# A change to a kernel

A Trainium2 kernel in raw Bass. Each change is traced through the code before it is run; then its result is given, and at the end why.

## The inputs

From the reference program:

~~~python
D_MODEL = 1024
BATCH = 1
SEQ = 256
DEPTH = 1
R_HEADS = 8
R_HEAD_DIM = 64
R_WIDTH = R_HEADS * R_HEAD_DIM
DECAY_LORA = 64
ICLR_LORA = 64
GATE_LORA = 160
LNX_EPS = 64e-5
R_COLS = 3 * R_WIDTH + DECAY_LORA + ICLR_LORA + GATE_LORA
N_Q_HEADS = 8
N_KV_HEADS = 2
GQA = N_Q_HEADS // N_KV_HEADS
HEAD_DIM = 64
N_WIDTH = N_Q_HEADS * HEAD_DIM
KV_WIDTH = N_KV_HEADS * HEAD_DIM
N_COLS = N_WIDTH + 6 * KV_WIDTH + 3 * N_Q_HEADS
CMP_BLOCK = 32
CMP_STRIDE = 16
CMP_HIDDEN = 256
SEL_BLOCK = 64
SEL_TOPK = 16
WINDOW = 512
Q_BLOCK = 128
ROPE_THETA = 500000.0
ROT_DIM = HEAD_DIM // 4
IN_COLS = R_COLS + N_COLS
MIX_WIDTH = R_WIDTH + N_WIDTH
D_FF = ((8 * D_MODEL + 3 * 256 - 1) // (3 * 256)) * 256
NORM_EPS = 1e-6
MASK = -1e30
FORCE = 1e6
DEPTH_2 = 2
CTX_LEN = 256
GRID_W = 64
N_MOD = 9
D_FF_2 = 2816
EPS = 1e-6
NEG_INF = -1e30
NA_HEADS = 4
NA_WIN_H_MAX = 8
NA_WIN_W = 16
NA_QCB = 16
NA_KCB = 32
NA_WIDTH = NA_HEADS * HEAD_DIM
POOL_WINDOWS = (2, 4, 8, 16)
POOL_GROUPS = 4
def setup_inputs(seed=0):
    out = dict(first_inputs(seed))
    for name, value in second_inputs(seed + 1).items():
        if name != "x":
            out[name + "_2"] = value
    return out
def setup_inputs(seed=0):
    import zlib
    import numpy as np
    out = dict(_drawn_inputs(seed))
    spreads = {}
    factors = {'norm_mix': 3.406,
     'w2': 3.703,
     'a0': 3.51,
     'k_k': 3.157,
     'lnx_w': 6.706,
     'lnx_b': 8.0,
     'pe_k': 8.0,
     'bk1': 8.0,
     'pe_v': 2.952,
     'bv1': 8.0,
     'norm_ffn': 3.924,
     'na_rpb_2': 8.0,
     'q_norm_g_2': 8.0,
     'k_norm_g_2': 8.0}
    for name, (base, spread) in spreads.items():
        noise = np.random.default_rng([zlib.crc32(name.encode()), seed]).standard_normal(out[name].shape)
        drawn = base * np.exp(spread * noise) if base else spread * noise
        out[name] = __import__('jax').numpy.asarray(drawn.astype(out[name].dtype))
    for name, factor in factors.items():
        out[name] = (out[name] * factor).astype(out[name].dtype)
    return out
~~~

## The kernel

This version passes the check below. Parts that the changes do not touch are left out, as marked.

~~~python
from contextlib import ExitStack
import math
import numpy as np
import concourse.bass as bass
from concourse import mybir
F32 = mybir.dt.float32
F32R = mybir.dt.float32r
I32 = mybir.dt.int32
ALU = mybir.AluOpType
ACT = mybir.ActivationFunctionType
AX_X = mybir.AxisListType.X
P = 128
D = 1024
KT = D // P
S = 256
T2 = 2 * S
FF = 2816
FT = FF // P
FH = FT // 2
R_COLS, N_COLS = 1824, 1304
LAYERS = 2
N_MOD = 9
HD = 64
# ... lines 24 to 29 left out
CH = KT * 2 * P
# ... lines 31 to 39 left out
    at, n = {}, 0
    for name, w in names:
        at[name] = (n, w)
        n += w
    return at, n
def const_array():
    at, n = const_layout()
# ... lines 47 to 103 left out
    for g, w in enumerate((2, 4, 8, 16)):
        lo = np.clip(t - w // 2, 0, S)
        hi = np.clip(t - w // 2 + w, 0, S)
# ... lines 107 to 115 left out
def vec_layout():
    names = [("norm_mix", 8), ("norm_ffn", 8), ("norm_final", 8), ("final_g", 8), ("norm_g", 48),
             ("mu", 15), ("w0", 4), ("a0", 4), ("k_k", 4), ("k_a", 4), ("r_k", 4), ("lnx_w", 4), ("lnx_b", 4),
             ("pe_k", 16), ("pe_v", 16), ("bk1", 2), ("bv1", 2), ("b_ada", 144), ("pool_scale", 4),
             ("q_g", 2), ("k_g", 2), ("c", 16)]
    at, n = {}, 0
    for name, w in names:
        at[name] = (n, w)
# ... lines 124 to 126 left out
VAT, VN = vec_layout()
# ... lines 128 to 131 left out
def one(ap):
    return ap.unsqueeze(1)
def wait(eng, sem, v):
    if not isinstance(v, int) or v > 0:
        eng.wait_ge(sem, v)
def chunk_loop(eng, base, n, body, lead=0, unroll=False):
# ... lines 138 to 141 left out
    if rest > 1:
        with eng.Fori(0, rest) as r:
# ... lines 144 to 149 left out
ADA = N_MOD * KT // 2
BATCHES = [(4, 5, 3), (9, 8, 3), (17, 3, 7)]
# ... lines 152 to 158 stand in the diff
    for first, n, _ in BATCHES:
        a, end = first, first + n
# ... lines 161 to 169 left out
class Product:
    def __init__(self, base, raw0, name, n, kt, mt, tokens, kind, first=0, tile0=0, ada=0, ada_at=(), inner=(0, 0)):
        self.base, self.name, self.n, self.kt, self.mt = base, name, n, kt, mt
        self.tokens, self.kind, self.first = tokens, kind, first
        self.ahead = None
        self.norm = None
# ... lines 176 to 181 stand in the diff
        self.raw0 = raw0
    def ada(self, k):
        return self.ada0 + self.ada_at.index(k)
    def place(self, k):
        return self.raw0 + k + sum(a <= k for a in self.ada_at) + (self.inner[1] if k >= self.inner[0] else 0)
    def loaded(self, k, r=0, back=0):
        x = self.place(k) - back
        return x // RING + r, x % RING
def plan():
    out = []
    n_ada = [0]
    def add(name, n, kt, mt, tokens, kind, first=0, tile0=0, ada_at=(), ):
        base = out[-1].end if out else 0
        raw0 = out[-1].raw0 + out[-1].n + len(out[-1].ada_at) + out[-1].inner[1] if out else 0
        if name == "w_out":
            raw0 += EARLY - AHEAD
            n_ada[0] = EARLY
        out.append(Product(base, raw0, name, n, kt, mt, tokens, kind, first, tile0, n_ada[0], tuple(ada_at),
                           INNER.get(name, (0, 0)) if first == 0 else (0, 0)))
        n_ada[0] += len(ada_at) + out[-1].inner[1]
    def add_gu(name, tokens, half, ada_at=()):
        head = RING if ada_at and half == 0 else 0
        if head:
            add(name, head, KT, 2, tokens, "gu")
        add(name, FH - head, KT, 2, tokens, "gu", half * FH + head, head, ada_at)
    add("w_in", 12, KT, 2, S, "proj1", ada_at=AHEAD_AT)
    add("w_tail", 1, KT, 1, S, "tail1")
    add("w_out", 4, KT, 2, S, "res")
    for half in range(2):
        add_gu("w_gu", S, half)
# ... lines 212 to 224 stand in the diff
        if a.kind != "tail1":
            a.ahead = b
# ... lines 227 to 231 left out
    for p, n in zip(gus, ["ffn", "0.0", "0.2", "1.0", "1.2"]):
        p.norm = n
    for p, n in zip(projs, ["0.1", "1.1"]):
        p.norm = n
    for p, n in zip(downs, ["0.0", "0.1", "1.0", "1.1", "final2"]):
        p.squares = n
# ... lines 238 to 243 stand in the diff
        if pr.name == "w_out":
            out += [(pr.base, a) for a in range(AHEAD, EARLY)]
        for k in range(pr.n):
            if k in pr.ada_at:
                out.append((pr.base + k, pr.ada(k)))
# ... lines 249 to 252 left out
def program(nc, dram, out):
    ctx = ExitStack()
    cursor = [16512]
    def place(name, shape, dt, off=None):
        n = int(np.prod(shape[1:])) * 4
        if off is None:
            off = cursor[0]
            cursor[0] += (n + 31) // 32 * 32
        return nc.alloc_sbuf_tensor_at(name, shape, dt, offset=off)
    def sem(name):
        return ctx.enter_context(nc.semaphore(name))
# ... lines 264 to 268 left out
    ff_hi = place("ff_hi", [P, FH, T2], F32R)
    ff_lo = place("ff_lo", [P, FH, T2], F32R)
    raw = [place(f"raw{i}", [P, CH], F32) for i in range(RING)]
# ... lines 272 to 275 left out
    vecs = place("vecs_sb", [P, VN], F32)
    at_mats = cursor[0]
    mats = place("mats_sb", [P, MN], F32)
    mod = place("mod", [P, LAYERS, N_MOD * KT, 2], F32)
    mod_tiles = mod[:].rearrange("p l j w -> p (l j) w")
    gmod = place("gmod", [P, LAYERS, 3, KT, 2], F32)
    half_gate = place("half_gate", [P, LAYERS, 2, KT, 2], F32)
    silu_c = place("silu_c", [P, KT, 32], F32)
# ... lines 284 to 305 left out
    psum = ctx.enter_context(nc.psum_tensor("ps", [P, 8, 512], F32))
    ps = [psum[:, i, :] for i in range(8)]
    def con(name, lo=0, hi=None):
        o, w = CAT[name]
        return consts[:, o + lo:o + (w if hi is None else hi)]
    def vcol(name, i=0, n=1, rows=slice(0, P)):
        o = VAT[name][0] + i
        return vecs[rows, o:o + n]
# ... lines 314 to 317 left out
    landed = [sem(f"landed{i}") for i in range(RING)]
    hi_ready = sem("hi_ready")
    lo_ready = sem("lo_ready")
# ... lines 321 to 347 left out
    dve_step = sem("dve_step")
    direct_landed = [sem(f"direct_landed{i}") for i in range(2)]
    direct_mult = sem("direct_mult")
# ... lines 351 to 356 stand in the diff
    lead_ready = sem("lead_ready")
    lead_used = sem("lead_used")
    shift_ready = sem("shift_ready")
    lift_mult = sem("lift_mult")
# ... lines 361 to 365 left out
    products = plan()
# ... lines 367 to 369 left out
    for pr in products:
# ... lines 371 to 382 left out
    norms = {"mix": (0, S), "ffn": (1, S)}
    for l in range(LAYERS):
# ... lines 385 to 388 left out
    def split_hi(act, c, at, slot, size):
        turn, b = at
        act.wait_ge(landed[b], 16 * (turn + 1))
        wait(act, chunk_mult, c - RING + 1)
        nc.scalar.activation(w_hi[slot][:, 0:size], raw[b][:, 0:size], ACT.Copy).then_inc(hi_ready, 1)
    def split_lo(dve, c, at, slot, size, cols=None, done=None):
        turn, b = at
        dve.wait_ge(hi_ready, c + 1)
        cols = slice(0, size) if cols is None else cols
        nc.vector.tensor_tensor(w_lo[slot][:, cols], raw[b][:, cols], w_hi[slot][:, cols].bitcast(F32),
                                ALU.subtract).then_inc(lo_ready if done is None else done, 1)
    def multiply(pe, pr, c, slot, banks, lhs, rhs, start=True, stop=True, before=None):
        pe.wait_ge(lo_ready, c + 1)
        wait(pe, chunk_drained, c - RING + 1)
# ... lines 403 to 422 left out
    def multiply_ada_part(pe, at, b, part, size):
        turn, slot = at
        pe.wait_ge(landed[slot], 16 * (turn + 1))
        n = KT // size
        for i in range(n):
            k = n * part + i
            w = raw[slot][:].rearrange("p (c k m f) -> p c k m f", c=size, m=2, f=P)[:, :, i]
            for g in range(4):
                c = slice(32 * g, 32 * (g + 1))
                last = nc.tensor.matmul(b[c].rearrange("p (c m f) -> p c m f", c=size, m=2), silu_c[:, k, :], w[:, :, :, c],
                                        start=k == 0, stop=k == KT - 1, tile_position=(0, 32 * g),
                                        skip_group_check=True)
        last.then_inc(ada_mult, 1)
    def multiply_ada(pe, at, b):
        turn, slot = at
        pe.wait_ge(landed[slot], 16 * (turn + 1))
        for k in range(KT):
            w = raw[slot][:, k * 2 * P:(k + 1) * 2 * P].rearrange("p (m f) -> p m f", m=2)
            for g in range(4):
                c = slice(32 * g, 32 * (g + 1))
                last = nc.tensor.matmul(b[c].rearrange("p (m f) -> p m f", m=2), silu_c[:, k, :], w[:, :, c],
                                        start=k == 0, stop=k == KT - 1, tile_position=(0, 32 * g))
        last.then_inc(ada_mult, 1)
    def multiply_shift(pe, pr):
        turn, slot = pr.loaded(0)
        pe.wait_ge(shift_ready, lifted(pr.norm) + 1)
        pe.wait_ge(landed[slot], 16 * (turn + 1))
        for k in range(KT):
            w = raw[slot][:].rearrange("p (m k f) -> p m k f", m=2, f=P)[:, :, k, :] if pr.kind == "gu" \
                else raw[slot][:, k * 2 * P:(k + 1) * 2 * P].rearrange("p (m f) -> p m f", m=2)
            for g in range(4):
                c = slice(32 * g, 32 * (g + 1))
                last = nc.tensor.matmul(ps[7][c, P:P + 64].rearrange("p (m f) -> p m f", m=2), shift_c[:, k, :],
                                        w[:, :, c], start=k == 0, stop=k == KT - 1, tile_position=(0, 32 * g))
# ... lines 457 to 463 stand in the diff
        dve.wait_ge(ada_turned, turned[0])
        to = 2 * a
        nc.vector.tensor_tensor(mod_tiles[:, bass.ds(to, 2 * n), :],
                                turn.rearrange("p (j f) -> p j f", f=32)[:, :, 0:2],
                                vecs[:, bass.ds(VAT["b_ada"][0] + to, 2 * n)].unsqueeze(2)
                                .to_broadcast([P, 2 * n, 2]), ALU.add).then_inc(ada_drained, n)
    early = [AHEAD]
    early_at = next(pr.raw0 for pr in products if pr.name == "w_out") - EARLY
# ... lines 472 to 483 left out
    def drain_shift(dve, key, step):
        dve.wait_ge(lift_mult, lifted(key) + 1)
# ... lines 486 to 491 left out
    def early_drain(dve, q):
        a, n, bk = BATCHES[q]
# ... lines 494 to 499 stand in the diff
    def inner_drain(dve, l, o):
        pr = inners[l]
        drain_ada(dve, pr.ada0 + 2 * o, 2, ps[6 + o % 2][:, S:S + P])
    inners = {"first" if p.name == "w_out" else int(p.name[-1]): p for p in products
# ... lines 504 to 509 left out
    def tokens_of(pr, i):
        if pr.kind == "proj2" and pr.name != "w_in_0" and IN2[i] not in (1, 2, 6):
# ... lines 512 to 515 left out
    def pe_lead(pe, pr, hooks):
# ... lines 517 to 520 left out
        pe.wait_ge(lo_ready, c + 1)
        wait(pe, chunk_drained, c - RING + 1)
        for k in range(KT):
            for hook in hooks.get(k, ()):
# ... lines 525 to 536 left out
    def pe_second_chunk(pe, pr, lhs):
        c = pr.base + 1
        n = tokens_of(pr, 1)
        pe.wait_ge(lo_ready, c + 1)
        wait(pe, chunk_drained, c - RING + 1)
# ... lines 542 to 554 left out
    def pe_third_by_halves(pe, pr, lhs):
        c = pr.base + 2
        pe.wait_ge(lo_ready, c + 1)
        wait(pe, chunk_drained, c - RING + 1)
# ... lines 559 to 569 left out
    def pe_product(pe, pr):
# ... lines 571 to 580 left out
        first = 0
# ... lines 582 to 588 left out
        elif pr.norm is not None:
# ... lines 590 to 592 left out
            else:
                pe.wait_ge(lo_ready, pr.base + 2)
            wait(pe, chunk_drained, pr.base)
            serial = units_before(pr.norm)
            nh = len(halves(pr.norm))
            for i, ks in [(i, [k]) for k in range(HEAD_K) for i in (0, 1)] + [(2, range(HEAD_K))] \
                    + [(i, range(HEAD_K, KT)) for i in range(RING)]:
                if i == 2 and ks[0] == 0:
                    pe.wait_ge(lo_ready, pr.base + RING)
# ... lines 602 to 633 left out
                pe_mixed(pe, attend_key(pr), k)
        def body(c, slot, k, r, before=None):
            if pr.kind == "proj1":
# ... lines 637 to 643 stand in the diff
            multiply(pe, pr, c, slot, [bank(slot, m, t) for m in range(pr.mt)], lhs, rhs, before=before)
        if pr.kind in ("down", "res"):
            body(pr.base, pr.base % RING, 0, 0, last_tile if pr.kind == "down" else mixed_tile)
            first = 1
        chunk_loop(pe, pr.base + first, pr.n - first, body, unroll=bool(pr.ada_at) or pr.kind == "proj1")
    def second_steps(pr, split, evac, hook, early=lambda: None):
        for i in range(pr.n):
            nxt = RING if i == 0 else i + 1
            if nxt < pr.n and (i == 0 or nxt > RING):
                split(pr.base + nxt, pr.loaded(nxt), (pr.base + nxt) % RING, pr.size)
            q = i - (pr.n - 2)
            if q >= 0:
                split(pr.end + q, pr.ahead.loaded(q), (pr.end + q) % RING, pr.ahead.size)
            if i == pr.n - 1:
                early()
            evac(pr.base + i, (pr.base + i) % RING, i)
            hook(i)
# ... lines 661 to 667 stand in the diff
            behind, at = (pr, pr.loaded(RING)) if pr.n > RING else (pr.ahead, pr.ahead.loaded(0))
            split(pr.base + RING, at, pr.base % RING, behind.size)
            for i in range(head):
                c = pr.base + i
                evac(c, c % RING, i)
            if pr.n == RING:
                return
        elif not chained:
            split(pr.base, pr.loaded(0), pr.base % RING, pr.size)
        soon = pr.squares is not None and pr.tokens == S and pr.ahead is not None
        if soon and hi:
            if pr.name == "w_out":
                split(pr.base + 1, pr.loaded(1), (pr.base + 1) % RING, pr.size)
            for i in range(pr.n):
                split(*two_behind(pr, i))
# ... lines 683 to 698 stand in the diff
                split(c + 1, pr.ahead.loaded(0), (c + 1) % RING, pr.ahead.size)
# ... lines 700 to 705 stand in the diff
            lead=0 if pr.norm is None else RING, unroll=context_ahead(pr, 0))
        for i in (pr.n - 2, pr.n - 1):
            body(pr.base + i, (pr.base + i) % RING, i, two_behind(pr, i))
    def staged_two_ahead(eng, pr, split, evac, hi=False):
        def body(c, slot, k, r):
            split(c + 2, pr.loaded(k + 2, r), (slot + 2) % RING, pr.size)
            evac(c, slot, k + RING * r)
        chunk_loop(eng, pr.base, pr.n - 2, body, unroll=leads(pr.squares) or context_ahead(pr, 0))
        ahead = [] if pr.ahead is None else [0, 1]
        if pr.squares == "0.0" and not hi:
            ahead.remove(1)
        for i in (pr.n - 2, pr.n - 1):
            c = pr.base + i
            while ahead and (hi or i == pr.n - 2 + ahead[0]):
                q = ahead.pop(0)
                split(pr.end + q, pr.ahead.loaded(q), (pr.end + q) % RING, pr.ahead.size)
            evac(c, c % RING, i)
# ... lines 723 to 727 left out
    chained = {pr.base: (n > 0 and products[n - 1].ahead is pr) or pr.name == "w_out" for n, pr in enumerate(products)}
    def attend_key(pr):
        return "first" if pr.name == "w_out" else int(pr.name[-1])
    def act_product(act, pr):
        t = pr.tokens
        def split(c, at, slot, size):
            split_hi(act, c, at, slot, size)
        def evac(c, slot, i):
            if pr.squares is not None:
                for m in range(pr.mt):
                    if m < pr.mt - 1 and isinstance(i, int) and i == pr.n - 1:
                        act.wait_ge(res_drained, ress.index(pr) + 1)
# ... lines 740 to 743 left out
                    wait(act, sq_added, added_before(pr.squares) + q - RING + 1)
# ... lines 745 to 764 left out
            if pr.kind == "proj2" and i == 0:
                n = tokens_of(pr, 0)
                for m in range(2):
                    act.wait_ge(scaled_ready, 2 * scaled_keys.index(pr.norm) + m + 1)
# ... lines 769 to 787 left out
            elif leads(pr.norm) and isinstance(i, int) and i == 0:
                act.wait_ge(scaled_ready, 2 * scaled_keys.index(pr.norm) + 1)
# ... lines 790 to 817 left out
    def add_square(dve, key, q, b, t):
        dve.wait_ge(sq_ready, KT * norm_serial(key) + q + 1)
        wait(dve, sq_added, added_before(key) + q)
        nc.vector.tensor_tensor(silu_g[:, 0:t], silu_g[:, 0:t], b[:, 0:t], ALU.add).then_inc(sq_added, 1)
    def dve_product(dve, pr, step, gate=None):
        t = pr.tokens
        def split(c, at, slot, size):
# ... lines 825 to 844 left out
        def evac(c, slot, i):
            first_lead = leads(pr.norm) and isinstance(i, int) and i == 0
            if pr.kind == "gu":
# ... lines 848 to 851 left out
                if first_lead:
                    up = gu[(slot + 2) % RING]
                    dve.wait_ge(scaled_ready, 2 * scaled_keys.index(pr.norm) + 2)
# ... lines 855 to 867 left out
            if pr.kind == "proj2" and i == 0:
# ... lines 869 to 871 left out
                dve.wait_ge(scaled_ready, 2 * scaled_keys.index(pr.norm) + 2)
# ... lines 873 to 879 left out
            for m in range(pr.mt):
# ... lines 881 to 910 left out
                if m < pr.mt - 1 and pr.squares is not None and isinstance(i, int) and i == pr.n - 1:
                    last.then_inc(res_drained, 1)
            last.then_inc(chunk_drained, 1)
            if pr.inner[1] and pr.kind == "res" and i == 1:
# ... lines 915 to 917 left out
                if key != "first":
                    dve_mods(dve, step, key, (2,))
# ... lines 920 to 922 left out
            if pr.squares is not None and not (isinstance(i, int) and i == pr.n - 1):
# ... lines 924 to 935 left out
        if pr.kind == "proj2":
            second_steps(pr, split, evac, lambda i: dve_second(dve, int(pr.name[-1]), i, step),
                         lambda: dve_early(dve, int(pr.name[-1]), step))
            return
        if pr.squares is not None:
# ... lines 941 to 944 left out
        if whole(pr):
            staged_whole(dve, pr, evac_whole)
# ... lines 947 to 953 stand in the diff
    def sq_cols(pr):
        return T2 if pr.squares == "0.0" else pr.tokens
    def summed_last(key):
        return 1 if key == "mix" else 0 if leads(key) else squared[key].mt
    def added_before(key):
        return sum(KT - summed_last(k) for k in list(norms)[:norm_serial(key)])
    def spreads_before(key):
        return sum(norms[k][1] // S + (k == "ffn") - (k == "0.0") for k in list(norms)[:norm_serial(key)])
    def columns(key):
        return {"ffn": 4, "0.0": 2}.get(key, norms[key][1] // P)
# ... lines 964 to 967 left out
    def norm_serial(key, a=False):
        keys = a_norms if a else list(norms)
        return keys.index(key)
    def units_before(key):
        return sum(KT * len(halves(k)) for k in a_norms[:a_norms.index(key)] if not whole_key(k))
    def gain(key, k, w):
        if "." not in key:
            name, i = {"mix": ("norm_mix", k), "ffn": ("norm_ffn", k), "final2": ("final_g", k)}[key]
# ... lines 976 to 987 left out
    feeds = {pr.norm: pr for pr in products if pr.norm is not None}
# ... lines 989 to 1004 left out
        if pr.squares in ("0.2", "1.2") and i < 2:
# ... lines 1006 to 1015 left out
        first, second = lead_tiles(key)
# ... lines 1017 to 1041 left out
    def copy_shift(dve, key):
        wait(dve, lift_mult, lifted(key))
# ... lines 1044 to 1076 left out
        pr = feeds.get(key)
# ... lines 1078 to 1081 left out
    def act_norm(act, key):
        n = norm_serial(key)
        left = splits_left(key)
        if key == "mix":
            for k in range(KT):
                wait(act, sq_added, k - RING + 1)
# ... lines 1088 to 1095 left out
        for c, at, slot, size in left[1:-1] if key == "mix" else left:
# ... lines 1097 to 1102 left out
        for k, parts in unit_order(key):
            if leads(key) and key not in after_res:
                if k < KT - 1:
                    act.wait_ge(lead_used, (KT - 1) * lead_keys.index(key) + k + 1)
# ... lines 1107 to 1118 left out
    def pe_norm(pe, key):
        n, t = norm_serial(key), norms[key][1]
        mean = con("ones")[:, 0:1]
        if key in alone:
            pr = alone[key]
            pe.wait_ge(ada_drained, pr.ada0)
# ... lines 1125 to 1168 left out
    def dve_norm(dve, key, step):
# ... lines 1170 to 1245 left out
        if leads(key):
            if key in alone:
                dve.wait_ge(ada_drained, alone[key].ada0 + 1)
# ... lines 1249 to 1272 left out
    def dve_mods(dve, step, l, ns):
        dve.wait_ge(ada_drained, ADA * l + 12 * (ns[-1] + 1))
        for n in ns:
            g = vcol("norm_g", (3 * l + n) * KT, KT).unsqueeze(2).to_broadcast([P, KT, 2])
            j = (3 * n + 1) * KT
            last = nc.vector.scalar_tensor_tensor(gmod[:, l, n], mod[:, l, j:j + KT, :], 1.0, g, ALU.add, ALU.mult)
            if l == 0 and n == 0:
                step(last)
                nc.vector.tensor_tensor(first_gain[:], gmod[:, 0, 0, :, 0], vcol("norm_final", 0, KT), ALU.mult)
        for i, j in enumerate((2, 8)):
            if 3 * ns[0] > j or j > 3 * ns[-1] + 2:
                continue
            last = nc.vector.tensor_scalar(half_gate[:, l, i], mod[:, l, j * KT:(j + 1) * KT, :], 0.5, None,
                                           ALU.mult)
        step(last)
# ... lines 1288 to 1299 left out
    hc = place("hc", [P, 4, 2 * NCMP], F32)
    kc = place("kc", [P, 2 * NCMP], F32)
    vct = place("vct", [P, 2, HD], F32)
# ... lines 1303 to 1308 stand in the diff
    lift = place("lift", [P, 2, 2], F32)
    lifts = [place(f"lifts{i}", [P, 2], F32) for i in range(RING)]
    def slot4(name, i, shape=(P, 4, S)):
# ... lines 1312 to 1513 left out
    def pe_ahead(pe, k):
        if k == 3:
            pe.wait_ge(silu_c_ready, 1)
        elif k == 4:
            pe.wait_ge(ada_drained, 1)
# ... lines 1519 to 1534 left out
        elif k == 11:
            pe.wait_ge(rw_dve, RD["kinv"])
            pe.wait_ge(ada_drained, AHEAD)
# ... lines 1538 to 1591 left out
    def dve_rwkv(dve, step):
# ... lines 1593 to 1633 left out
        def upper(i):
            V.tensor_tensor(a16[i][:], bank_pair(4 * i)[:, :, 0, :], bc(con("m16"), 8), ALU.mult).then_inc(rw_dve, 1)
        def outside(i):
            V.tensor_tensor(aoff[i][:], bank_pair(4 * i)[:, :, 0, :], bc(con("moff"), 8), ALU.mult)
            V.tensor_tensor(rb[i][:], bank_pair(4 * i)[:, :, 1, :], bc(con("m_u"), 8), ALU.mult).then_inc(rw_dve, 1)
# ... lines 1639 to 1644 left out
        for i in range(2):
# ... lines 1646 to 1648 left out
            V.tensor_tensor(rk[i][:], x2[:, :, 1, :], bc(con("m_u"), 8), ALU.mult).then_inc(rw_dve, 1)
        for i in range(2):
            dve.wait_ge(rw_dve, RD[f"a16.{i}"])
            V.tensor_tensor(tinv[i][:], a16[i][:], bc(con("ident64"), 8), ALU.add).then_inc(rw_dve, 1)
# ... lines 1653 to 1668 left out
        for i in range(2):
            for c in range(2):
                s = 2 * i + c
                rows = slice(c * HD, (c + 1) * HD)
                dve.wait_ge(rw_pe, RP[f"u.{s}"])
                dve.wait_ge(rw_dve, RD[f"qv.{i}"])
                V.tensor_tensor(ut[i][rows].rearrange("p (b m) t -> p b (m t)", b=2), psum[rows, UB:UB + 2, 0:256],
                                qq[i][rows].rearrange("p (b m) t -> p b (m t)", b=2), ALU.add).then_inc(rw_dve, 1)
# ... lines 1677 to 1784 left out
    def pe_rwkv(pe):
# ... lines 1786 to 1822 left out
        pe.wait_ge(ada_drained, BATCHES[1][0])
        half = [slice(0, HD), slice(HD, P)]
# ... lines 1825 to 1909 left out
        def outputs(i):
            for c in range(2):
                for m in range(4):
                    for par in range(2):
                        j = 4 * par + m
                        o = ps[4 + 2 * i + c][half[par], m * CHUNK:(m + 1) * CHUNK]
                        M(o, v_tok[half[c], i, tok_cols(j)], rk[i][half[c], j, :], start=m == 0, stop=False,
                          skip_group_check=True)
                        last = M(o, ut[i][half[c], j, :], rb[i][half[c], j, :], start=False, stop=False,
                                 skip_group_check=True)
# ... lines 1920 to 2010 left out
                j.col, j.tile, j.tok = i * P, 4 + m, mixed_at("first")
# ... lines 2012 to 2052 left out
        slot = (score_slot(key) + j % 2) % RING
# ... lines 2054 to 2058 left out
    def pe_scores(pe, key, t):
        _, jobs, j0 = stage_of[key]
        j, x = j0 + t, jobs[t]
        wait(pe, at_exp, j - 1)
# ... lines 2063 to 2076 left out
    def pe_attend(pe, key):
# ... lines 2078 to 2081 left out
        def turn(j, x):
            for par in range(2):
                pe.wait_ge(at_norm, 2 * j + par + 1)
                wait(pe, at_pt, 2 * (j - 1) + par + 1)
# ... lines 2086 to 2089 left out
        def pv(j, x):
            shared = j - j0 < inners[key].inner[1]
            pe.wait_ge(at_pt, 2 * j + 2)
            if j % 2 == 0:
                wait(pe, at_olo, j // 2 - 1)
# ... lines 2095 to 2100 left out
            if x.cmp is not None:
                for par in range(2):
                    last = nc.tensor.matmul(o[HALF[par]], x.cmp[par][0], x.cmp[par][1], start=False, stop=True,
                                            skip_group_check=shared)
            last.then_inc(at_pv, 1)
        n = len(jobs)
        for t in range(n + 3):
# ... lines 2108 to 2111 left out
            if 3 <= t < inners[key].inner[1] + 3:
# ... lines 2113 to 2115 left out
                if key == "first" and t == 5:
                    pe.wait_ge(ada_drained, EARLY)
                if t % 2:
                    wait(pe, at_olo, (j0 + t - 3) // 2 - 1)
# ... lines 2120 to 2124 left out
    def act_attend(act, key):
        _, jobs, j0 = stage_of[key]
        n = len(jobs)
        def exps(t, par):
# ... lines 2129 to 2131 left out
            wait(act, at_trans, 2 * (j - 2) + par + 1)
# ... lines 2133 to 2140 left out
        def turned(t, par):
            j, x = j0 + t, jobs[t]
            act.wait_ge(at_trans, 2 * j + par + 1)
            if par == 0:
                wait(act, at_pv, j - 1)
# ... lines 2146 to 2168 left out
    def dve_max(dve, key, t, step):
# ... lines 2170 to 2174 left out
        if x.scaled:
            wait(dve, at_exp, j - 1)
# ... lines 2177 to 2213 left out
        first = EARLY_JOBS
# ... lines 2215 to 2259 left out
    def pe_first(pe):
        nc.tensor.matmul(ps[1][:, S:S + 2 * NCMP], con("rot1"), kc[:], start=True, stop=True).then_inc(pr_pe, 1)
# ... lines 2262 to 2275 left out
        for hh in range(8):
            par, g = hh % 2, hh // 4
            rows = slice(par * HD, (par + 1) * HD)
# ... lines 2279 to 2290 left out
        pe.wait_ge(ada_drained, BATCHES[2][0])
# ... lines 2292 to 2305 left out
    def act_first(act):
        nc.scalar.activation(unit_r[:], con("ident"), ACT.Copy).then_inc(ahead_ready, 1)
        nc.scalar.activation(ahead_r[:], con("causal"), ACT.Copy, scale=1 / SCALE).then_inc(ahead_ready, 1)
# ... lines 2309 to 2325 left out
    def dve_first(dve, step):
# ... lines 2327 to 2351 left out
        V.tensor_tensor(cs[:], cs[:], cmx[:].unsqueeze(2).to_broadcast([P, 16, NCMP]), ALU.subtract).then_inc(pr_dve, 1)
# ... lines 2353 to 2368 left out
        V.tensor_tensor(cs[:], cs[:], cfac[:].unsqueeze(2).to_broadcast([P, 16, NCMP]), ALU.mult).then_inc(pr_dve, 1)
# ... lines 2370 to 2400 left out
    def pe_second(pe, pr, i, m):
# ... lines 2402 to 2405 left out
        def turn(tile, b):
# ... lines 2407 to 2416 left out
        elif (i, m) == (4, 0):
# ... lines 2418 to 2426 left out
            M(ps[6][:, 0:S], con("rot2"), p2[:, 12, 0:S], start=False, stop=True,
              skip_group_check=True).then_inc(pr_pe, 1)
# ... lines 2429 to 2474 left out
        for at, v, b in ((4, 2, 7), (5, 0, 7), (6, 1, 6)):
# ... lines 2476 to 2539 left out
    def load_bias(eng, l):
        for q in range(4):
            for i in range(2):
                for r in range(2):
# ... lines 2544 to 2546 left out
                    eng.dma_start(dst, src).then_inc(nb_loaded, 16)
# ... lines 2548 to 2563 left out
    def pool_mix(pool, l):
        G = nc.gpsimd
        def pstep(ins):
            pool_count[0] += 1
            ins.then_inc(pool_step, 1)
            pool.wait_ge(pool_step, pool_count[0])
        for w in range(2 if l == 0 else 1):
# ... lines 2571 to 2575 left out
            inv = con("pool_inv").rearrange("p (a b) -> p a b", a=2)
            for n, (d0, d1) in enumerate(((1, 0), (1, 1), (2, 2), (4, 4))):
                lo, hi = 8, S + 24
                a, b = pu[n % 2], pu[1 - n % 2]
                pstep(G.tensor_tensor(b[:, :, lo:hi], a[:, :, lo - d0:hi - d0], a[:, :, lo + d1:hi + d1], ALU.add))
                rows = slice((n % 2) * HD, (n % 2 + 1) * HD)
                pstep(G.tensor_tensor(dst[n // 2][rows], b[rows, n // 2, 16:16 + S], inv[rows, n // 2, :], ALU.mult))
# ... lines 2583 to 2586 left out
    flow = []
    todo = list(products)
    def take(n):
        return [("product", todo.pop(0)) for _ in range(n)]
    def take_ffn():
        n = 1
        while n < len(todo) and todo[n].norm is None and todo[n].kind in ("gu", "down"):
            n += 1
# ... lines 2595 to 2608 stand in the diff
    def _(sp):
        sp.dma_start(h[:, :, 0:S], dram["x"][:, :, 0:S]).then_inc(x_loaded, 16)
        sp.dma_start(vecs[:], dram["vecs"]).then_inc(consts_loaded, 16)
        sp.dma_start(consts[:, 0:2 * P], dram["consts"][:, 0:2 * P]).then_inc(consts_loaded, 16)
        def load_ada(sp, b, a, part, size):
            if size == 1:
                sp.dma_start(raw[b][:], dram["w_ada"][a]).then_inc(landed[b], 16)
                return
            n = KT // size * 2 * P
            src = dram["w_ada"][a - part:a - part + size].rearrange("c p x -> p c x")
# ... lines 2619 to 2625 stand in the diff
                x = pr.place(k) - back - RING
                if x >= 0:
                    for s, v in freed_by[x]:
                        sp.wait_ge(s, v + RING * r)
            def load(c, slot, k, r, pr=pr):
                i = k + RING * r
                if k == pr.inner[0]:
                    for a in range(pr.inner[1]):
                        free(k, r, pr.inner[1] - a)
                        b = pr.loaded(k, r, pr.inner[1] - a)[1]
                        load_ada(sp, b, pr.ada0 + a, a % 2, min(pr.inner[1], 2))
                if k in pr.ada_at:
                    free(k, r, 1)
                    b = pr.loaded(k, r, 1)[1]
                    sp.dma_start(raw[b][:], dram["w_ada"][pr.ada(k)]).then_inc(landed[b], 16)
                free(k, r, 0)
                b = pr.loaded(k, r)[1]
                sp.dma_start(raw[b][:, 0:pr.size], source(pr, i)).then_inc(landed[b], 16)
                if isinstance(c, int) and c == RING - 1:
                    sp.dma_start(pos_i[:], dram["positions"].to_broadcast([P, S])).then_inc(pos_loaded, 16)
# ... lines 2646 to 2653 left out
            if pr.name == "w_out":
                for a in range(AHEAD, EARLY):
# ... lines 2656 to 2658 left out
                    for s, v in freed_by[x - RING]:
# ... lines 2660 to 2662 left out
            chunk_loop(sp, pr.base, pr.n, load, 2 * RING if pr.inner[1] or leads(pr.norm) else RING, bool(pr.ada_at) or pr.kind in ("proj1", "proj2"))
# ... lines 2664 to 2693 left out
    def _(act):
# ... lines 2695 to 2699 left out
        for kind, x in flow:
# ... lines 2701 to 2716 left out
    def _(dve):
        made = [0]
        def step(ins):
            made[0] += 1
            ins.then_inc(dve_step, 1)
            dve.wait_ge(dve_step, made[0])
# ... lines 2723 to 2728 stand in the diff
        for kind, x in flow:
            if kind == "norm":
                if x == "0.0":
# ... lines 2732 to 2738 left out
            elif kind == "product":
# ... lines 2740 to 2746 left out
                elif x.name in ("w_out_0", "w_out_1"):
                    l = int(x.name[-1])
                    gate = lambda j, w, l=l: mod[:, l, bass.ds(5 * KT + j, 1), w:w + 1].rearrange("p a b -> p (a b)")
                dve_product(dve, x, step, gate)
# ... lines 2751 to 2758 stand in the diff
            elif kind == "attend":
                dve_attend(dve, x, step)
def kernel(**inputs):
# ... lines 2762 to 2770 left out
    def ffn(gate, up):
        return _np.concatenate([chunks(gate, P), chunks(up, P)], axis=2)
    def down(w):
        return _np.concatenate([chunks(w[:FH * P], P), chunks(w[FH * P:], P)], axis=0)
    w_in = g["w_in"][0]
    tail = _np.zeros((D, P), w_in.dtype)
# ... lines 2777 to 2779 left out
    def put(name, a, o=0, rows=P):
        vec[:rows, VAT[name][0] + o:VAT[name][0] + o + a.shape[1]] = a
# ... lines 2782 to 2790 left out
    put("b_ada", cols(g["b_ada_2"]))
# ... lines 2792 to 2843 left out
~~~

## The check

Each version is built for the chip and then run in the instruction-level simulator with its race detector on. The run must end, and the outputs must be finite and agree with the reference within bounds. A version can fail by a data race, a semaphore race, a deadlock, NaN or inf, wrong values, a read of memory that it has not written, or a refusal by the build. The simulator fills memory that was never written with NaN and refuses most reads of bytes that still belong to an earlier tile.

## Change 1, to the kernel above

~~~diff
--- before.py
+++ after.py
@@ -152,7 +152,7 @@
 EARLY = 20
 AHEAD_AT = (3, 8, 9, 10)
 AHEAD = len(AHEAD_AT)
-INNER = {"w_out": (1, 8), "w_out_0": (2, 24), "w_out_1": (2, 10), "w_gu": (2, 1), "w_gu1_0": (2, 1), "w_in_0": (2, 1),
+INNER = {"w_out": (1, 8), "w_out_0": (2, 16), "w_out_1": (2, 4), "w_gu": (2, 1), "w_gu1_0": (2, 1), "w_in_0": (2, 1),
          "w_gu2_0": (2, 1), "w_gu1_1": (2, 1), "w_in_1": (2, 1)}
 def groups():
     out = {}
@@ -176,6 +176,7 @@
         self.squares = None
         self.tile0 = tile0
         self.ada0, self.ada_at = ada, ada_at
+        self.summed = bool(ada_at) and name in ("w_gu2_0", "w_gu1_1")
         self.inner = inner
         self.size = kt * mt * P
         self.end = base + n
@@ -212,13 +213,13 @@
         add("w_dn", KT, FH, 1, S, "down", half * KT)
     for l in range(LAYERS):
         for half in range(2):
-            add_gu(f"w_gu1_{l}", T2, half, range(4) if l == 0 and half == 0 else ())
+            add_gu(f"w_gu1_{l}", T2, half, range(4) if l == 0 and half == 0 else range(2, FH) if l and half else ())
             add(f"w_dn1_{l}", KT, FH, 1, T2, "down", half * KT)
         add(f"w_in_{l}", 7, KT, 2, T2, "proj2")
         t = T2 if l == 0 else S
         add(f"w_out_{l}", 4, KT, 2, t, "res")
         for half in range(2):
-            add_gu(f"w_gu2_{l}", t, half)
+            add_gu(f"w_gu2_{l}", t, half, range(2, FH, 2) if l == 0 and half else ())
             add(f"w_dn2_{l}", KT, FH, 1, t, "down", half * KT)
     assert n_ada[0] == LAYERS * ADA
     for a, b in zip(out, out[1:]):
@@ -238,6 +239,14 @@
     for p, n in zip(ress, ["ffn", "0.2", "1.2"]):
         p.squares = n
     return out
+SUMMED = [pr.ada(k) for pr in plan() if pr.summed for k in pr.ada_at]
+ONE_ROW = ADA + 5 * KT // 2
+def rows_of(a):
+    return 1 if a >= ONE_ROW else 2
+def rows_before(a):
+    return KT * sum(rows_of(b) for b in SUMMED if b < a)
+def multiplied(a):
+    return a - sum(b < a for b in SUMMED)
 def load_order(products):
     out = []
     for pr in products:
@@ -351,6 +360,8 @@
     silu_c_ready = sem("silu_c_ready")
     silu_c_cleared = sem("silu_c_cleared")
     ada_mult = sem("ada_mult")
+    row_step = sem("row_step")
+    row_folded = sem("row_folded")
     ada_drained = sem("ada_drained")
     ada_turned = sem("ada_turned")
     lead_hi_ready = sem("lead_hi_ready")
@@ -457,7 +468,7 @@
         last.then_inc(lift_mult, 1)
     turned = [0]
     def drain_ada(dve, a, n, b, turn=None):
-        dve.wait_ge(ada_mult, a + n)
+        dve.wait_ge(ada_mult, multiplied(a + n))
         turned[0] += 1
         turn = rt[:, 0:64 * n] if turn is None else turn
         nc.vector.transpose(turn, b).then_inc(ada_turned, 1)
@@ -494,6 +505,45 @@
         drain_ada(dve, a, n, ps[bk][:, 0:64 * n])
     def stream_drain(dve, a):
         drain_ada(dve, a, 1, ps[6][:, 0:64], flat(mx[:])[:, 0:64])
+    def rows_due(pr, k):
+        return [j for j in pr.ada_at if j - 2 + rows_of(pr.ada(j)) == k]
+    def dve_rows(dve, pr, k):
+        a, (turn, slot) = pr.ada(k), pr.loaded(k, 0, 1)
+        dve.wait_ge(landed[slot], 16 * (turn + 1))
+        wait(dve, row_folded, SUMMED.index(a))
+        n = rows_before(a)
+        w_t = raw[slot][:].rearrange("p (k f) -> p k f", f=2 * P)
+        for i in range(KT):
+            for w in range(rows_of(a)):
+                c = silu_c[:, i, w:w + 1]
+                if i == 0:
+                    ins = nc.vector.tensor_scalar(row_sum[:, w, :], w_t[:, i, :], c, None, ALU.mult)
+                else:
+                    dve.wait_ge(row_step, n + 1 - rows_of(a))
+                    ins = nc.vector.scalar_tensor_tensor(row_sum[:, w, :], w_t[:, i, :], c, row_sum[:, w, :], ALU.mult,
+                                                         ALU.add)
+                ins.then_inc(row_step, 1)
+                n += 1
+    def fold_rows(pe, pr, k):
+        for j in rows_due(pr, k):
+            a = pr.ada(j)
+            pe.wait_ge(row_step, rows_before(a + 1))
+            pe.wait_ge(ada_drained, a)
+            for m in range(2):
+                for w in range(rows_of(a)):
+                    last = nc.tensor.matmul(ps[6][:, 2 * m + w:2 * m + w + 1], row_sum[:, w, m * P:(m + 1) * P],
+                                            con("ones")[:, 0:1], start=m == 0 and w == 0, stop=True,
+                                            skip_group_check=True)
+            last.then_inc(row_folded, 1)
+    def dve_rows_end(dve, pr, k):
+        for j in rows_due(pr, k):
+            a = pr.ada(j)
+            dve.wait_ge(row_folded, SUMMED.index(a) + 1)
+            n = rows_of(a)
+            nc.vector.scalar_tensor_tensor(mod_tiles[:, 2 * a:2 * a + 2, 0:n],
+                                           ps[6][:, 0:4].rearrange("p (m w) -> p m w", m=2)[:, :, 0:n], float(D),
+                                           vecs[:, VAT["b_ada"][0] + 2 * a:VAT["b_ada"][0] + 2 * a + 2].unsqueeze(2)
+                                           .to_broadcast([P, 2, n]), ALU.mult, ALU.add).then_inc(ada_drained, 1)
     def inner_ada(pe, l, a):
         pr = inners[l]
         multiply_ada_part(pe, pr.loaded(pr.inner[0], 0, pr.inner[1] - a), ps[6 + a // 2 % 2][:, S:S + P], a % 2, 2)
@@ -637,7 +687,9 @@
                 pe_ahead(pe, first + k)
             if first + k == pr.n - 1 and isinstance(c, int) and leads(pr.squares) and "." in pr.squares:
                 multiply_shift(pe, feeds[pr.squares])
-            if first + k in pr.ada_at:
+            if pr.summed:
+                fold_rows(pe, pr, first + k)
+            elif first + k in pr.ada_at:
                 pe.wait_ge(ada_drained, pr.ada(first + k))
                 wait(pe, chunk_drained, c - RING + 1)
                 multiply_ada(pe, pr.loaded(first + k, 0, 1), ps[6][:, 0:64])
@@ -661,7 +713,7 @@
     def two_behind(pr, i):
         at, q = (pr, i + 2) if i + 2 < pr.n else (pr.ahead, i + 2 - pr.n)
         return pr.base + i + 2, at.loaded(q), (pr.base + i + 2) % RING, at.size
-    def staged(eng, pr, split, evac, chained, evac_ada=None, hi=False):
+    def staged(eng, pr, split, evac, chained, evac_ada=None, hi=False, rows=None, rows_end=None):
         head = 0
         if pr.norm is not None:
             head = RING
@@ -683,16 +735,20 @@
                 evac(pr.base + i, (pr.base + i) % RING, i)
             return
         def body(c, slot, k, r):
-            if head + k in pr.ada_at and evac_ada is not None:
+            if head + k in pr.ada_at and evac_ada is not None and not pr.summed:
                 evac_ada(pr.ada(head + k))
             if k or pr.name not in ("w_out_0", "w_out_1"):
                 split(c + 1, pr.loaded(head + k + 1, r), (slot + 1) % RING, pr.size)
             if soon and k == pr.n - 2:
                 split(c + 2, pr.ahead.loaded(0), (slot + 2) % RING, pr.ahead.size)
+            if pr.summed and rows is not None and head + k + 2 in pr.ada_at:
+                rows(pr, head + k + 2)
             evac(c, slot, head + k + RING * r)
+            if pr.summed and rows is not None:
+                rows_end(pr, head + k)
         chunk_loop(eng, pr.base + head, pr.n - 1 - head, body, unroll=bool(pr.ada_at) or leads(pr.squares) or context_ahead(pr, 0) or pr.kind == "proj1")
         c = pr.end - 1
-        if pr.n - 1 in pr.ada_at and evac_ada is not None:
+        if pr.n - 1 in pr.ada_at and evac_ada is not None and not pr.summed:
             evac_ada(pr.ada(pr.n - 1))
         if pr.ahead is not None:
             if not soon:
@@ -700,6 +756,8 @@
             if pr.ahead.norm and not soon:
                 split(c + 2, pr.ahead.loaded(1), (c + 2) % RING, pr.ahead.size)
         evac(c, c % RING, pr.n - 1)
+        if pr.summed and rows is not None:
+            rows_end(pr, pr.n - 1)
     def staged_whole(eng, pr, body):
         chunk_loop(eng, pr.base, pr.n - 2, lambda c, slot, k, r: body(
             c, slot, k + RING * r, (c + 2, pr.loaded(k + 2, r), (slot + 2) % RING, pr.size)),
@@ -947,7 +1005,8 @@
         elif two_ahead(pr):
             staged_two_ahead(dve, pr, split, evac)
         else:
-            staged(dve, pr, split, evac, chained[pr.base], lambda a: stream_drain(dve, a))
+            staged(dve, pr, split, evac, chained[pr.base], lambda a: stream_drain(dve, a),
+                   rows=lambda x, k: dve_rows(dve, x, k), rows_end=lambda x, k: dve_rows_end(dve, x, k))
     squared = {pr.squares: pr for pr in products if pr.squares is not None}
     ress = [pr for pr in products if pr.kind == "res"]
     projs = [pr for pr in products if pr.kind == "proj2"]
@@ -1303,6 +1362,7 @@
     at_rope = cursor[0]
     cos1 = place("cos1", [P, S], F32)
     sin1 = place("sin1", [P, S], F32)
+    row_sum = place("row_sum", [P, 2, 2 * P], F32, at_rope)
     at_pos = cursor[0]
     pos_i = place("pos_i", [P, S], I32)
     shift_c = place("shift_c", [P, KT, 32], F32, at_pos)
@@ -2595,14 +2655,15 @@
         return take(n)
     flow += [("norm", "mix")] + take(2) + [("rwkv", None), ("first", None), ("attend", "first")]
     def with_mods(steps, l):
-        at = 2 if l == 0 else 1
+        at = 2 if l[0] == 0 else 1
         return steps[:-at] + [("mods", l)] + steps[-at:]
-    flow += take(1) + [("norm", "ffn")] + with_mods(take_ffn(), 0)
+    flow += take(1) + [("norm", "ffn")] + with_mods(take_ffn(), (0, (0, 1)))
     for l in range(LAYERS):
-        flow += [("norm", f"{l}.0")] + take_ffn() + [("norm", f"{l}.1")] + take(1)
+        flow += [("norm", f"{l}.0")] + (with_mods(take_ffn(), (l, (1,))) if l else take_ffn())
+        flow += [("norm", f"{l}.1")] + take(1)
         flow += [("attend", l)]
         flow += take(1) + [("norm", f"{l}.2")]
-        flow += with_mods(take_ffn(), l + 1) if l + 1 < LAYERS else take_ffn()
+        flow += with_mods(take_ffn(), (l + 1, (0,))) if l + 1 < LAYERS else take_ffn()
     flow += [("norm", "final2")]
     block = ctx.enter_context(nc.Block())
     @block.sync
@@ -2619,7 +2680,7 @@
             sp.dma_start(raw[b][:].rearrange("p (c x) -> p c x", c=size),
                          src[:, :, n * part:n * (part + 1)]).then_inc(landed[b], 16)
         lifts = {pr.base: lifted(key) + 1 for key, pr in feeds.items() if "." in key}
-        freed_by = [[(ada_mult, ada + 1)] if ada >= 0 else [(lo_ready, c + 1)] + [(lift_mult, lifts.get(c))] * (c in lifts)
+        freed_by = [[(row_step, rows_before(ada + 1))] if ada in SUMMED else [(ada_mult, multiplied(ada + 1))] if ada >= 0 else [(lo_ready, c + 1)] + [(lift_mult, lifts.get(c))] * (c in lifts)
                     for c, ada in load_order(products)]
         for pr in products:
             def free(k, r, back, pr=pr):
@@ -2723,6 +2784,7 @@
         for i, v in enumerate((1e-6, 64e-5, 1e-6 * 2.0 ** -20)):
             last = nc.vector.memset(eps[:, i:i + 1], v)
         step(last)
+        nc.vector.memset(mod_tiles[:, 2 * ONE_ROW:, :], 0.0)
         nc.vector.memset(silu_c[:], 0.0).then_inc(silu_c_cleared, 1)
         dve.wait_ge(consts_loaded, 32)
         dve.wait_ge(x_loaded, 16)
@@ -2751,8 +2813,8 @@
             elif kind == "rwkv":
                 dve_rwkv(dve, step)
             elif kind == "mods":
-                dve_mods(dve, step, x, (0, 1))
-                if x == 0:
+                dve_mods(dve, step, *x)
+                if x[0] == 0:
                     copy_shift(dve, "0.0")
             elif kind == "first":
                 dve_first(dve, step)
~~~

### Trace

1. The diff, hunk by hunk.
- INNER: w_out_0 24→16, w_out_1 10→4.
- `summed` flag; `ada_at` for the second halves of w_gu1_1 (`range(2, FH)`) and w_gu2_0 (`range(2, FH, 2)`).
- SUMMED, ONE_ROW, rows_of, rows_before, multiplied.
- Semaphores `row_step`, `row_folded`; `drain_ada` waits on `multiplied(a + n)`.
- New `dve_rows` (raw, silu_c, row_sum), `fold_rows` (PE, bank 6 columns 0:4), `dve_rows_end` (bank 6 to mod).
- PE body and `staged` call them.
- `row_sum` placed over cos1/sin1.
- Mods steps become tuples (layer, ns); layer 1 is split.
- `freed_by` for summed chunks; memset of the mod tail.

2. Does the count still meet `assert n_ada[0] == LAYERS * ADA` (72)? w_out starts at 20, +8=28; w_gu 29; w_gu1_0 head piece 30, then four 34; w_in_0 35; w_out_0 51; w_gu2_0 first half 52; its second half has 2,4,6,8,10, giving 52..56, total 57; w_gu1_1 first half 58; second half has 2..10, nine, 58..66, total 67; w_in_1 68; w_out_1 72. It meets the assert. For half 1, `head` is 0, so neither product is cut. SUMMED is 52..56 and 58..66. Inner counts remain even, as the paired drains need.

3. Which tiles may skip the context column? ONE_ROW=36+20=56, chunk 5 of layer 1 onward: the gate of w_out_1 and norm 1.2, whose tokens are S. Norm 1.1 uses chunks 3 and 4, tiles 48..55, with two rows. `dve_mods` for n=2 reads both columns, and the unwritten w=1 column was filled by `memset(mod_tiles[:, 2 * ONE_ROW:, :], 0.0)`. That closes the unwritten read.

4. Arithmetic. `dve_rows` forms sum over k of silu_c[p,k,w]·W[p,k,col], 256 columns. `fold_rows` multiplies row_sum's 128 columns, transposed, by `con("ones")[:, 0:1]`, giving [128,1]. The result is scaled by `float(D)`. The constant's value is in left-out lines, but pe_norm names the same slice `mean`, consistent with 1/1024. Column m*128+f goes to tile 2a+m, partition f, which matches the old transpose (partition 32g+f).

5. PSUM bits: the (m=0,w=0) matmul has start=True and clears bank 6 in all four quadrants; columns 1,2,3 then find clear bits and overwrite, as the Trainium skill's PSUM page says. With one row, columns 0 and 2 are written, and `[:, :, 0:n]` with n=1 reads 0 and 2. `dve_rows_end` has one PSUM input and one SBUF input, fp32, which is legal. `row_sum` as stationary and `ones` as moving are both SBUF fp32.

6. Same-engine hazard in the row chain. Two rows: the op at count n needs the op at n-2, meaning row_step ≥ n-1, and the code waits `n + 1 - rows_of(a)` = n-1. One row: it waits n. This is exact. For the next tile, i=0 overwrites row_sum after `wait(dve, row_folded, SUMMED.index(a))`, so PE has read it. Only DVE increments row_step and only PE increments row_folded.

7. Does each tile get rows, a fold and an end? w_gu2_0, n=11: the DVE loop has k=0..9, and rows run at k=0,2,4,6,8. Due: two-row tiles j=2,4,6,8 at k=j; tile 56 (j=10, one row) at k=9. w_gu1_1: rows at k=0..8, due at k=1..9. PE visits k=0..10. All are covered, provided both products take the `staged` branch; `whole` and `two_ahead` are left out.

8. Deadlock, w_gu1_1. DVE k=0: split chunk 1, rows 58 (row_folded ≥ 5, met by the w_gu2_0 folds), evac 0. PE k=1: fold 58 waits for row_step through 58 (done) and ada_drained ≥ 58 (tile 57, drained for the norm), then multiplies chunk 1. DVE k=1: split 2, rows 59 wait row_folded 6, met by that fold, which precedes multiply 1; evac 1; end gives 59. PE k=2: fold 59 needs drained 59, given at DVE k=1, whose evac needs only multiply 1. Last: DVE k=8 computes rows 66 after fold 65 at PE k=8, and PE k=9 folds 66. No cycle. Middle of w_gu2_0: rows 53 at DVE k=2 wait for fold 52 at PE k=2, which needs rows from DVE k=0.

9. Loads. w_gu1_1 order: chunk0 R, chunk1 R+1, ada2 R+2, chunk2 R+3, ada3 R+4, chunk3 R+5. ada3 needs chunk1 split (k=0); chunk3 needs row_step through ada2 (k=0). ada10 at R+18 needs chunk8 at R+15, split at k=7, before rows at k=8. In w_gu2_0, ada4 at R+5 needs ada2 at R+2. `loaded(k, 0, 1)` gives the place before chunk k, where SP puts it. The following down product sees these frees in its first RING trips, which are lead, r=0.

10. ada_mult: PE now increments only for unsummed tiles, and `multiplied` subtracts the summed ones below; SP uses it too. Waits hidden in left-out lines cannot be checked.

11. Bank 6 conflict: `fold_rows` omits the old chunk_drained wait. Its row_step wait follows DVE's evac of the preceding product in queue order, and ada_drained ≥ a covers the previous drain's read. w_gu1_0 streamed into bank 6 at T2 width likewise, and the DVE read is covered by the ada_drained wait of the next fold.

12. Mods: (1,(0,)) waits 48 where 57 are drained. (1,(1,)) waits 60, placed after the second gu half and before the last down, where 67 are drained. Its half_gate loop skips j=2 and j=8; `last` is still the gain op. Norm 1.1 comes later. `x[0] == 0` keeps copy_shift once.

13. row_sum is 2048 bytes, exactly cos1+sin1, ending at at_pos, so shift_c is untouched. Are cos1/sin1, or another tenant of at_rope, live in layer 0's last FFN or layer 1's first? The names suggest the first model's rope, but their users are left out. This stays open.

14. silu_c read by DVE: its ACT write is ordered through silu_c_ready, PE and the ada_mult waits. The head memset of mod precedes every drain on DVE.

15. No fault appears in the printed lines. The riskiest new access is row_sum rewritten while PE folds it, closed by `wait(dve, row_folded, SUMMED.index(a))`; what remains is the hidden tenancy of at_rope and the hidden branch choice. The forecast is a pass.

Verdict before the run: it passes the check (chance of passing: 77 in 100).

### Result

The version passed the check. It also gave the right result on a Trainium2 chip.

## Why change 1 passed

A near version read memory that it had not written, or went out of bounds:

~~~text
RuntimeError: Attempt to read data for sbuf tensor mod_66 (id: 23) accessed memory that's partially uninitialized
~~~

From that version to this one:

~~~diff
--- before.py
+++ after.py
@@ -2785,4 +2785,5 @@
             last = nc.vector.memset(eps[:, i:i + 1], v)
         step(last)
+        nc.vector.memset(mod_tiles[:, 2 * ONE_ROW:, :], 0.0)
         nc.vector.memset(silu_c[:], 0.0).then_inc(silu_c_cleared, 1)
         dve.wait_ge(consts_loaded, 32)
~~~

The place most likely to break is the context column of the modulation tiles. `rows_of` returns 1 from `ONE_ROW` = 36 + 20 = 56, so for chunks 56 and 58 to 66 `dve_rows_end` writes only `mod_tiles[:, 2 * a:2 * a + 2, 0:n]` with n = 1. The old `drain_ada` wrote both columns. `dve_mods` still reads both: for layer 1, n = 2, `mod[:, l, j:j + KT, :]` with j = 56 covers chunks 64 to 67, and 64 to 66 are summed.

The line that keeps this right is `nc.vector.memset(mod_tiles[:, 2 * ONE_ROW:, :], 0.0)`, ahead of every drain. The near version differs only by lacking it, and its message names `mod_66` as partially uninitialized. The reading instruction is not named; the n = 2 gain is likely. The rule comes from the message and the check: no read of unwritten memory. In the passing kernel the two-column `drain_ada` gave this protection.

The reused `row_sum` is guarded on both sides: `wait(dve, row_folded, SUMMED.index(a))` before the overwrite, and `pe.wait_ge(row_step, rows_before(a + 1))` before the fold. In bank 6, `start=m == 0 and w == 0` clears the bits once per fold, and the other columns then overwrite, as the Trainium skill's PSUM page states for trn2.

The trace in hindsight. Step 3 decided it: it named the unwritten column and the memset that fills it, which the near version confirms.
Step 2 is false in "Inner counts remain even": the two changed counts, 16 and 4, are even, but `w_gu`, `w_gu1_0`, `w_in_0` and others have 1.
Step 9 rested on a RING of 3, whose line is not printed. Step 3 also mixes its units: 56 is chunk 20 of layer 1, where modulation vector 5 begins, and norm 1.1 takes vectors 3 and 4, which are chunks 48 to 55, not tiles 48 to 55; its conclusion stands. Step 7 assumed the `staged` branch, step 4 the value of `ones`, and step 13 guessed from names who uses `at_rope`. Step 11 leaned on queue order for an earlier bank 6 read, with the deciding bank use unprinted.
The passes in the simulator and on the chip settle that these gave no failure in those runs; they do not show which hidden line orders them.

To carry over. When a change writes fewer columns of a tile than the code it replaces, list every later reader that still takes the full width and find the line that initialises the remaining columns.
